# A change to a kernel

A Trainium2 kernel in Tile for eight cores. Each change is traced through the code before it is run; then its result is given, and at the end why.

## The inputs

From the reference program:

~~~python
D_MODEL = 1024
BATCH = 1
SEQ = 128
DEPTH = 1
DEC_BATCH = 1
DEC_SEQ = 1024
PAST_LEN = 128
GRID_W = 64
CHUNK = 128
D_G = 1024
G_HEADS = 8
G_DIM = D_G // G_HEADS
D_RNN = 1024
LRU_HEADS = 16
LRU_DIM = D_RNN // LRU_HEADS
CONV_W = 4
CONV_PAD_L = 2
LRU_C = 8.0
D_FF = 4 * D_MODEL
N_MOD = 6
EPS = 1e-6
SPLITS = [D_G, 2 * D_G, 2 * D_G + D_RNN, 2 * D_G + 2 * D_RNN, 2 * D_G + 2 * D_RNN + D_MODEL]
IN_COLS = 2 * D_G + 2 * D_RNN + 2 * D_MODEL
kernel_name = "hybrid_gmlp_rglru_diffusion_step"
_drawn_inputs = setup_float32
def setup_float32(seed: int = 0) -> dict:
    key = jax.random.key(0)
    ks = jax.random.split(key, 32)
    nrm = lambda k, s, sc: jax.random.normal(k, s, jnp.float32) * sc
    p_lam = jax.random.uniform(ks[20], (DEPTH, 2, D_RNN), jnp.float32, 0.9, 0.999)
    return {
        'x_prompt': nrm(ks[0], (BATCH, SEQ, D_MODEL), 1.0),
        'x_sample': nrm(ks[1], (DEC_BATCH, DEC_SEQ, D_MODEL), 1.0),
        'state_lru': nrm(ks[2], (DEC_BATCH, DEPTH, 2, D_RNN), 0.5),
        'c': nrm(ks[3], (DEC_BATCH, D_MODEL), 1.0),
        'c_ctx': nrm(ks[4], (D_MODEL,), 1.0),
        'w_ada': nrm(ks[5], (DEPTH, D_MODEL, N_MOD * D_MODEL), 0.5 * D_MODEL ** -0.5),
        'b_ada': nrm(ks[6], (DEPTH, N_MOD * D_MODEL), 0.01),
        'g_pre_mix': 1.0 + nrm(ks[7], (DEPTH, D_MODEL), 0.05),
        'g_post_mix': 1.0 + nrm(ks[8], (DEPTH, D_MODEL), 0.05),
        'g_pre_mlp': 1.0 + nrm(ks[9], (DEPTH, D_MODEL), 0.05),
        'g_post_mlp': 1.0 + nrm(ks[10], (DEPTH, D_MODEL), 0.05),
        'w_in': nrm(ks[11], (DEPTH, D_MODEL, IN_COLS), D_MODEL ** -0.5),
        'g_sgu': 1.0 + nrm(ks[12], (DEPTH, D_G), 0.05),
        'w_sp': nrm(ks[13], (DEPTH, G_HEADS, CHUNK, CHUNK), CHUNK ** -0.5),
        'b_sp': 1.0 + nrm(ks[14], (DEPTH, G_HEADS, CHUNK), 0.05),
        'conv_w': nrm(ks[15], (DEPTH, CONV_W, D_RNN), CONV_W ** -0.5),
        'conv_b': nrm(ks[16], (DEPTH, D_RNN), 0.01),
        'w_ra': nrm(ks[17], (DEPTH, 2, LRU_HEADS, LRU_DIM, LRU_DIM), LRU_DIM ** -0.5),
        'b_ra': nrm(ks[18], (DEPTH, 2, D_RNN), 0.1),
        'w_ri': nrm(ks[19], (DEPTH, 2, LRU_HEADS, LRU_DIM, LRU_DIM), LRU_DIM ** -0.5),
        'b_ri': nrm(ks[21], (DEPTH, 2, D_RNN), 0.1),
        'lam': jnp.log(p_lam) - jnp.log1p(-p_lam),
        'w_br_g': nrm(ks[22], (DEPTH, D_G, D_MODEL), D_G ** -0.5),
        'w_br_r': nrm(ks[23], (DEPTH, D_RNN, D_MODEL), D_RNN ** -0.5),
        'w_out': nrm(ks[24], (DEPTH, D_MODEL, D_MODEL), D_MODEL ** -0.5),
        'w_ff1': nrm(ks[25], (DEPTH, D_MODEL, D_FF), D_MODEL ** -0.5),
        'w_ff2': nrm(ks[26], (DEPTH, D_FF, D_MODEL), D_FF ** -0.5),
    }
def setup_float32(seed=0):
    import zlib
    import numpy as np
    out = dict(_drawn_inputs(seed))
    spreads = {}
    factors = {'state_lru': 7.429,
     'g_post_mix': 4.33,
     'g_pre_mlp': 3.628,
     'g_post_mlp': 4.108,
     'g_sgu': 7.947,
     'b_sp': 8.0,
     'b_ra': 2.868}
    for name, (base, spread) in spreads.items():
        noise = np.random.default_rng([zlib.crc32(name.encode()), seed]).standard_normal(out[name].shape)
        drawn = base * np.exp(spread * noise) if base else spread * noise
        out[name] = __import__('jax').numpy.asarray(drawn.astype(out[name].dtype))
    for name, factor in factors.items():
        out[name] = (out[name] * factor).astype(out[name].dtype)
    return out
def setup_inputs():
    return {k: jnp.asarray(v).astype(jnp.bfloat16) for k, v in setup_float32(0).items()}
~~~

## The kernel

This version passes the check below. Parts that the changes do not touch are left out, as marked.

~~~python
from contextlib import ExitStack
from concourse import mybir, bass
from concourse.libnrt import PhysicalAddress, get_dma_mask_from_physical, logical_to_physical_core_id
from concourse.masks import make_identity
BF = mybir.dt.bfloat16
F32 = mybir.dt.float32
AF = mybir.ActivationFunctionType
OP = mybir.AluOpType
ET = mybir.EngineType
AX = ("core_a", "core_b", "hbm")
EPS = 1e-6
def input_shard_spec():
    return {
        "x_prompt": (None, AX, None),
        "x_sample": (None, AX, None),
        "c": (None, AX),
        "c_ctx": (AX,),
        "w_ada": (None, AX, None),
        "state_lru": (None, None, None, AX),
        "g_sgu": (None, AX),
        "w_sp": (None, AX, None, None),
        "b_sp": (None, AX, None),
# ... lines 23 to 32 left out
def kernel(tc, ins, outs):
    nc = tc.nc
    P = 128
    NO = 144
    NH = (64, 80)
    HL = ((0, 64), (64, 144))
    FL = ((0, 96), (96, 144))
    SYNC = mybir.DependencyInfo(mybir.DependencyClass.Sync, mybir.DependencyReason.DATA)
    xp, xsamp = ins["x_prompt"][0], ins["x_sample"][0]
    out_p, out_s, out_st = outs[0][0], outs[1][0], outs[2][0, 0]
    with ExitStack() as es:
# ... lines 44 to 46 left out
        def zbank(dt=F32, name="zb"):
            return ps.tile([P, 512 if dt == F32 else 1024], dt, name=name, tag="z", bufs=6)
        def sbank(shape, dt=F32, name="sbk"):
            return ps.tile(shape, dt, name=name, tag="s", bufs=2)
        xh = big.tile([P, 4, 8, 256], BF, name="xh", tag="xt")
        xhpr = cst.tile([P, 8, P], BF, name="xhpr")
        ss_all = cst.tile([P, 8, 9], F32, name="ss_all")
        ag_all = [cst.tile([P, 8, NO], BF, name=f"ag_all{j}") for j in range(2)]
        yg_all = cst.tile([P, 8, NO], BF, name="yg_all")
        yr_all = cst.tile([P, 8, NO], BF, name="yr_all")
        h2p = [cst.tile([P, 8, n], BF, name=f"h2p{i}") for i, n in enumerate(NH)]
        fr = [cst.tile([P, 8, hi - lo], BF, name=f"fr{i}") for i, (lo, hi) in enumerate(FL)]
        st_all = cst.tile([2, 8, P], BF, name="st_all")
        tok_all = cst.tile([P, 8, 1], F32, name="tok_all")
        wbr2 = [big.tile([P, 8, 1024], BF, name=f"wb{i}") for i in range(2)]
# ... lines 62 to 64 left out
        cc = es.enter_context(tc.collective(
            replica_groups=[list(range(8))], sems=23,
            shared_outs=[t[:] for t in (xh, xhpr, ss_all, *ag_all, yg_all, yr_all, *h2p, *fr, st_all, tok_all,
                                        *wbr2)]))
        sems = list(cc.sems)
        es.enter_context(tc.manual_schedule(engines={ET.PE, ET.Activation, ET.DVE, ET.Pool, ET.SP}))
        def allgather(dst, src, sem, pat="R p f -> S p R f"):
            inc = cc.remote_dma_broadcast_einops(dst[:], src[:], remote_sem=sem, repeat=pat)
            cc.wait_inc(sem, inc, acquire=[dst[:]])
        def alltoall(dst, src, sem, pat="R p S f -> S p R f"):
            inc = cc.remote_dma_broadcast_einops(dst[:], src[:], remote_sem=sem, rearrange=pat)
            cc.wait_inc(sem, inc, acquire=[dst[:]])
        def arms():
            for arm in tc.SwitchCoreId([ET.Pool], n=128):
                me = arm.logical % 8
                def target(r):
                    pd = logical_to_physical_core_id(arm.logical - me + r, arm.node_id_4 & 1, trn_type="TRN2")
                    pa = PhysicalAddress.from_phys(pd)
                    return dict(pid=pa.pnc, routing_id=pa.rid, dma_engine_mask=get_dma_mask_from_physical(arm.pa.phys, pd))
                yield me, target
        def to_partner(dst, src, sem, **kw):
            for me, target in arms():
                cc.remote_dma(dst[:], src, remote_sem=sem, **kw, **target(me ^ 1))
            cc.wait_inc(sem, 16, acquire=[dst[:]])
        chain = []
        def bigload(out, in_, depth=3, after=None):
            d = nc.sync.dma_start(out=out, in_=in_)
            if len(chain) >= depth:
                tc.add_manual_dep(d.ins, chain[-depth].ins.name, SYNC, reason="load depth")
            if after is not None:
                tc.add_manual_dep(d.ins, after.ins.name, SYNC, reason="leave the queues to the exchange")
            chain.append(d)
        U, V, XR, GR, GA, GB = range(6)
        rvb = cst.tile([56, P], BF, name="rvb")
        rv2 = cst.tile([12, P], BF, name="rv2")
        cvb = cst.tile([P, 1], BF, name="cvb")
        rv3 = cst.tile([24, P], BF, name="rv3", tag="rvb")
        cT = cst.tile([P, 2], BF, name="cT")
        wada = ins["w_ada"][0]
        ada1 = [big.tile([P, 1024], BF, name=f"ada1{m}", tag=f"w{6 + m}") for m in range(2)]
        xo_row = big.tile([P, 1024], BF, name="xo_row", tag="th2")
        xo_pr = big.tile([P, P], BF, name="xo_pr", tag="th3")
        epst = cst.tile([P, 1], F32, name="epst")
        nc.vector.memset(epst[:], EPS)
        warm = cst.tile([P, 1], F32, name="warm")
        nc.scalar.activation(warm[:], epst[:], AF.Tanh)
        with nc.allow_non_contiguous_dma("one value per partition"):
            nc.scalar.dma_start(out=cT[:, 0:1], in_=ins["c"].rearrange("o p -> p o"))
            nc.sync.dma_start(out=xo_row[:], in_=xsamp)
            nc.scalar.dma_start(out=cT[:, 1:2], in_=ins["c_ctx"].rearrange("(p o) -> p o", o=1))
        nc.scalar.dma_start(out=xo_pr[:], in_=xp.rearrange("r (k p) -> (r k) p", p=P))
        nc.sync.dma_start(out=ada1[0][:], in_=wada[:, 0:1024])
        wsrc = ins["w_in"][0].rearrange("(k p) n -> p k n", p=P)
        win = [big.tile([P, 8, P], BF, name=f"win{m}", tag=f"w{m}") for m in range(6)]
        def load_w(m, after=None):
            bigload(win[m][:], wsrc[:, :, bass.ds(pid * 128 + m * 1024, 128)], after=after)
        nc.sync.dma_start(out=ada1[1][:], in_=wada[:, 1024:2048])
        pid = nc.sync.partition_id()
        load_w(XR)
        nc.sync.dma_start(out=rvb[0:48, :], in_=ins["b_ada"][0].rearrange("(k p) -> k p", p=P))
        nc.sync.dma_start(out=rvb[48:56, :], in_=ins["g_pre_mix"][0].rearrange("(k p) -> k p", p=P))
        nc.sync.dma_start(out=rv2[0:4, :], in_=ins["conv_w"][0])
        ada2 = big.tile([P, 4096], BF, name="ada2", tag="ada2")
        def load_br(t, nm):
            src = ins[nm][0].rearrange("(k p) n -> p k n", p=P)
            for h in range(4):
                bigload(t[:, 2 * h:2 * h + 2], src[:, 2 * h:2 * h + 2])
        def late_loads(after):
            load_w(V, after)
            with nc.allow_non_contiguous_dma("one value per partition"):
                nc.sync.dma_start(out=cvb[:], in_=ins["conv_b"].rearrange("o p -> p o"))
            for gi, nm in enumerate(("w_ra", "w_ri")):
                for h in range(2):
                    nc.sync.dma_start(out=wblk[64 * h:64 * h + 64, 2 * gi:2 * gi + 2, 64 * h:64 * h + 64],
                                      in_=ins[nm][0, :, h].rearrange("d i j -> i d j"))
            load_w(U)
            load_w(GA)
            for h in range(2):
                bigload(ada2[:, 2048 * h:2048 * h + 2048], wada[:, 2048 + 2048 * h:4096 + 2048 * h])
            load_w(GR)
            load_w(GB)
            for j, nm in enumerate(("g_post_mix", "g_pre_mlp", "g_post_mlp")):
                nc.sync.dma_start(out=rv3[8 * j:8 * j + 8, :], in_=ins[nm][0].rearrange("(k p) -> k p", p=P))
            load_br(wbg, "w_br_g")
        ident = cst.tile([P, P], BF, name="ident")
        make_identity(nc, ident[:])
        ones = cst.tile([P, P], BF, name="ones")
        nc.vector.memset(ones[:], 1.0)
        mhalf = cst.tile([P, 16], F32, name="mhalf")
        nc.vector.memset(mhalf[:], -0.5)
        quart = cst.tile([P, 1], F32, name="quart")
        nc.vector.memset(quart[:], 0.25)
        wblk = cst.tile([P, 4, P], BF, name="wblk")
        nc.vector.memset(wblk[:], 0.0)
        rowt = cst.tile([P, 256], BF, name="rowt")
        nc.vector.memset(rowt[:], 0.0)
        xrb = big.tile([P, 1158], BF, name="xrb", tag="xrb")
        nc.vector.memset(xrb[:, 0:2], 0.0)
        nc.vector.memset(xrb[:, 1026:1029], 0.0)
        nc.vector.memset(xrb[:, 1157:1158], 0.0)
        blk = big.tile([P, P], F32, name="blk", tag="L3")
        nc.gpsimd.memset(blk[:], 1.0)
        for sg, base in ((1, 0), (-1, 7)):
            nc.gpsimd.affine_select(out=blk[:], in_=blk[:], compare_op=OP.is_ge, fill=0.0, base=base,
                                    pattern=[[-8 * sg, 16], [0, 8]], channel_multiplier=sg)
        nc.gpsimd.dma_start(out=rv2[8:10, :], in_=ins["state_lru"][0, 0])
        nc.gpsimd.dma_start(out=rv2[10:12, :], in_=ins["lam"][0])
        thc = cst.tile([P, 2], F32, name="thc")
        tch = cst.tile([P, 2], F32, name="tch")
        scT = cst.tile([P, 2], BF, name="scT")
        ssx = cst.tile([P, 2], F32, name="ssx")
        sxp = cst.tile([P, 2], F32, name="sxp")
        rsx = cst.tile([P, 2], F32, name="rsx")
        junk = big.tile([P, 1024], BF, name="junk", tag="L5")
        xhr = big.tile([P, 1024], BF, name="xhr", tag="L0")
        xhp = big.tile([P, P], BF, name="xhp", tag="L1")
        nc.vector.scalar_tensor_tensor(junk[:, 0:512], xo_row[:, 0:512], 1.0 / 1024, xo_row[:, 0:512], OP.mult, OP.mult, accum_out=ssx[:, 0:1])
        nc.scalar.activation(junk[:, 512:1024], xo_row[:, 512:1024], AF.Square, scale=1.0 / 32, accum_out=ssx[:, 1:2])
        nc.scalar.activation(thc[:], cT[:], AF.Tanh, scale=0.5)
        nc.scalar.dma_start(out=rv2[4:6, :], in_=ins["b_ra"][0])
# ... lines 185 to 192 left out
        v1 = cst.tile([P, 56], F32, name="v1")
        cs = cst.tile([P, 2], F32, name="cs")
        ncs = cst.tile([P, 2], F32, name="ncs")
        def modpart(w, n, dst):
            for t in range(n):
                nc.tensor.matmul(dst[:, 2 * t:2 * t + 2], lhsT=w(t), rhs=scT[:], start=True, stop=True, skip_group_check=True)
        def keep_warm(n):
            wps = zbank()
            for _ in range(n):
                nc.tensor.matmul(wps[:, 0:P], lhsT=ident[:], rhs=ones[:], start=True, stop=True)
        xhs = big.tile([P, 4, 256], BF, name="xhs", tag="L2")
        xhps = big.tile([P, P], BF, name="xhps", tag="gu")
        xo = big.tile([P, 8, NO], BF, name="xo")
        def rows_T(rows, dst, after, between={}):
            tps = []
            for j in range(4):
                tps.append(zbank(BF))
                for kk in range(2):
                    nc.tensor.transpose(tps[j][:, 128 * kk:128 * kk + 128], rows[:, 256 * j + 128 * kk:256 * j + 128 * kk + 128], ident[:])
                if j in between:
                    between[j]()
            for j in range(4):
                d = (nc.scalar.copy if j >= 2 else nc.vector.tensor_copy)(
                    dst(j), tps[j][:, 0:256].rearrange("p (k t) -> p k t", t=128))
                after(j, d)
        def prompt_T(pr):
            tpp = zbank(BF)[:, 0:P]
            nc.tensor.transpose(tpp, pr[:], ident[:])
            return tpp.rearrange("p (r k) -> p k r", k=8)
        pm1 = zbank()
        m1p = cst.tile([P, 32], F32, name="m1p", tag="mp")
        def early_mod(h):
            for t in range(8 * h, 8 * h + 8):
                nc.tensor.matmul(pm1[:, 2 * t:2 * t + 2], lhsT=ada1[h][:, 128 * (t - 8 * h):128 * (t - 8 * h) + 128], rhs=scT[:],
                                 start=True, stop=True, skip_group_check=True)
        def send_piece(j, d):
            if j == 0:
                nc.vector.tensor_copy(m1p[:], pm1[:, 0:32])
                allgather(mod1_all, m1p, sems[0])
            allgather(xh[:, j], xhs[:, j], sems[(1, 15, 17, 18)[j]])
            if j == 0:
                nc.vector.scalar_tensor_tensor(junk[:, 0:128], xo_pr[:], 1.0 / 1024, xo_pr[:], OP.mult, OP.mult, accum_out=sxp[:, 0:1])
        early_mod(0)
        rows_T(xhr, lambda j: xhs[:, j].rearrange("p (k t) -> p k t", t=128), send_piece, {0: lambda: early_mod(1), 1: lambda: keep_warm(5)})
        keep_warm(4)
        sps_ = sbank([P, 1], name="sps_")
        nc.tensor.matmul(sps_[:], lhsT=blk[:], rhs=sxp[:, 0:1], start=True, stop=True)
        nc.vector.tensor_scalar(sxp[:, 1:2], sps_[:], EPS, None, OP.add)
        nc.gpsimd.tensor_tensor(rsx[:, 1:2], sxp[:, 1:2], mhalf[:, 0:1], OP.pow)
        tpb = sbank([P, 56], BF, "tpb")
        nc.tensor.transpose(tpb[:], rvb[:], ident[0:56, 0:56])
        nc.vector.tensor_copy(v1[:], tpb[:])
        rows_T(xo_row, lambda j: xo[:, 2 * j:2 * j + 2, 0:128], lambda j, d: None)
        nc.vector.tensor_scalar(xhp[:], xo_pr[:], rsx[:, 1:2], None, OP.mult)
        tpv2 = zbank(BF)[:, 0:12]
        nc.tensor.transpose(tpv2, rv2[:], ident[0:12, 0:12])
        keep_warm(1)
        xhp_T = prompt_T(xhp)
        xop_T = prompt_T(xo_pr)
        keep_warm(4)
        v2 = cst.tile([P, 35], F32, name="v2")
        lamt = cst.tile([P, 2], F32, name="lamt")
        convw, convb = v2[:, 24:28], v2[:, 28:29]
        hS = big.tile([P, 8, 1152], BF, name="hS", tag="hS")
        A1 = cst.tile([P, 8, 2], F32, name="A1")
        m1 = cst.tile([P, 16, 2], F32, name="m1", tag="ms")
        def modsum(dst, src, o):
            nc.vector.tensor_reduce(dst.rearrange("p n c -> p (n c)"), src.rearrange("p r n -> p n r"), mybir.AxisListType.X, OP.add)
            nc.vector.tensor_tensor(dst, dst, v1[:, o:o + dst.shape[1]].unsqueeze(2).broadcast_to(list(dst.shape)), OP.add)
        modsum(m1[:], mod1_all, 0)
        nc.vector.scalar_tensor_tensor(A1[:], m1[:, 8:16], 1.0, v1[:, 48:56].unsqueeze(2).broadcast_to([P, 8, 2]), OP.add, OP.mult)
        def modulate(j):
            for kk in range(2):
                k = 2 * j + kk
                dst, src = hS[:, k, 0:1024].rearrange("p (r t) -> p r t", t=128), xh[:, j, :, 128 * kk:128 * kk + 128]
                if kk and j < 2:
                    nc.scalar.activation(dst, src, AF.Identity, scale=A1[:, k, 0:1], bias=m1[:, k, 0:1])
                else:
                    nc.vector.tensor_scalar(dst, src, A1[:, k, 0:1], m1[:, k, 0:1], OP.mult, OP.add)
        def modulate_prompt(k, eng):
            dst = hS[:, k, 1024:1152].rearrange("p (r t) -> p r t", t=16)
            src = xhpr[:, :, 16 * k:16 * k + 16]
            if eng is nc.scalar:
                nc.scalar.activation(dst, src, AF.Identity, scale=A1[:, k, 1:2], bias=m1[:, k, 1:2])
            else:
                eng.tensor_scalar(dst, src, A1[:, k, 1:2], m1[:, k, 1:2], OP.mult, OP.add)
        PIECES = ((0, 512), (512, 1024), (1024, 1152))
        def zpiece(m, lo, hi):
            zp = zbank()
            for k in range(8):
                nc.tensor.matmul(zp[:, 0:hi - lo], lhsT=win[m][:, k, :], rhs=hS[:, k, lo:hi], start=(k == 0), stop=(k == 7))
            return zp
        W = 1155
        xr_ps = {}
        def xr_mm(j):
            for i, (lo, hi) in enumerate(PIECES[0:2]):
                if j == 0:
                    xr_ps[i] = zbank()
                for k in (2 * j, 2 * j + 1):
                    nc.tensor.matmul(xr_ps[i][:, 0:hi - lo], lhsT=win[XR][:, k, :], rhs=hS[:, k, lo:hi], start=(k == 0), stop=(k == 7))
        def xr_ev(j):
            lo, hi = PIECES[j]
            off = 2 + lo if lo < 1024 else 1029
            (nc.scalar.copy if j == 1 else nc.vector.tensor_copy)(xrb[:, off:off + hi - lo], xr_ps[j][:, 0:hi - lo])
        gv = big.tile([P, 9, P], BF, name="gv", tag="gv")
        gsq = big.tile([P, 9, P], BF, name="gsq", tag="gsq")
        ssv = cst.tile([P, 9], F32, name="ssv")
        v_ps = {}
        def v_mm(c):
            c0 = c // 4 * 4
            if c == c0:
                v_ps[c0] = zbank()
            for k in range(8):
                nc.tensor.matmul(v_ps[c0][:, 128 * (c - c0):128 * (c - c0) + 128], lhsT=hS[:, k, 128 * c:128 * c + 128],
                                 rhs=win[V][:, k, :], start=(k == 0), stop=(k == 7))
        def v_ev(c0, c1):
            nc.scalar.activation(gv[:, c0:c1], v_ps[c0][:, 0:128 * (c1 - c0)].rearrange("p (c f) -> p c f", f=P), AF.Gelu_apprx_tanh)
        dg = cst.tile([P, 4, P], BF, name="dg")
        hb = cst.tile([P, 4], F32, name="hb")
        sp = cst.tile([P, 8], F32, name="sp")
        def small_consts():
            nc.vector.tensor_copy(v2[:, 24:28], tpv2[:, 0:4])
            nc.vector.tensor_copy(v2[:, 29:35], tpv2[:, 4:10])
            nc.vector.tensor_copy(lamt[:], tpv2[:, 10:12])
            lam = lamt[:]
            nc.vector.tensor_scalar(sp[:, 0:2], lam, -1.0, None, OP.mult)
            nc.vector.tensor_tensor(sp[:, 2:4], lam, sp[:, 0:2], OP.min)
            nc.vector.tensor_scalar(hb[:], v2[:, 29:33], 0.5, None, OP.mult)
        def softplus():
            nc.scalar.activation(sp[:, 4:6], sp[:, 2:4], AF.Exp)
            nc.scalar.activation(sp[:, 6:8], sp[:, 4:6], AF.Ln, bias=1.0)
            nc.scalar.activation(warm[:], epst[:], AF.Gelu_apprx_tanh)
        def decay_consts():
            nc.vector.tensor_copy(v2[:, 28:29], cvb[:])
            nc.vector.scalar_tensor_tensor(cs[:], sp[:, 0:2], 0.0, sp[:, 6:8], OP.max, OP.add)
            nc.vector.tensor_scalar(ncs[:], cs[:], -4.0, None, OP.mult)
            nc.vector.tensor_scalar(cs[:], cs[:], -8.0, None, OP.mult)
        xsq = big.tile([P, 8, NH[0]], BF, name="xsq", tag="L4")
        s1 = big.tile([P, NH[0]], F32, name="s1", tag="rl")
        wsp = cst.tile([P, P], BF, name="wsp", tag="wsp")
        d = nc.vector.tensor_copy(xhps[:].rearrange("p (k t) -> p k t", t=16), xhp_T)
        allgather(xhpr, xhps, sems[21])
        late_loads(d)
        for j in range(4):
            modulate(j)
            xr_mm(j)
            if j == 0:
                small_consts()
                nc.vector.tensor_copy(xo[:, :, 128:144], xop_T)
                keep_warm(4)
                for k in range(4):
                    nc.gpsimd.tensor_scalar(dg[:, k], ident[:], convw[:, k:k + 1], None, OP.mult)
                nc.gpsimd.dma_start(out=wsp[:], in_=ins["w_sp"][0, 0])
                nc.gpsimd.dma_start(out=rowt[0:1, 0:128], in_=ins["b_sp"][0])
                nc.gpsimd.dma_start(out=rowt[0:1, 128:256], in_=ins["g_sgu"][:, :])
            if j == 1:
                softplus()
            if j == 3:
                for i in range(2):
                    xr_ev(i)
                decay_consts()
        xc = big.tile([P, W], BF, name="xc", tag="xc")
        GP = ((0, 511), (511, 1023), (1023, W))
        def conv(j):
            lo, hi = GP[j]
            zp = zbank()
            for k in range(4):
                nc.tensor.matmul(zp[:, 0:hi - lo], lhsT=dg[:, k], rhs=xrb[:, lo + k:hi + k], start=(k == 0), stop=(k == 3))
            if j == 1:
                nc.scalar.activation(xc[:, lo:hi], zp[:, 0:hi - lo], AF.Identity, bias=convb)
            else:
                nc.vector.tensor_scalar(xc[:, lo:hi], zp[:, 0:hi - lo], convb, None, OP.add)
        th = [big.tile([P, W], F32, name=f"th{g}", tag=f"L{2 + g}") for g in range(2)]
        th += [big.tile([P, W], BF, name=f"th{g}", tag=f"th{g}") for g in (2, 3)]
        def gate(g, j):
            lo, hi = GP[j]
            gp = zbank()
            nc.tensor.matmul(gp[:, 0:hi - lo], lhsT=wblk[:, g, :], rhs=xc[:, lo:hi], start=True, stop=True)
            nc.scalar.activation(th[g][:, lo:hi], gp[:, 0:hi - lo], AF.Tanh, bias=hb[:, g:g + 1], scale=0.5)
        v_mm(0)
        conv(0)
        conv(1)
        v_mm(1)
        for k in range(8):
            modulate_prompt(k, nc.vector if k % 2 else nc.gpsimd)
        gate(0, 0)
        gate(1, 0)
        v_mm(2)
        gate(2, 0)
        gate(3, 0)
        xr_ps[2] = zpiece(XR, 1024, 1152)
        xr_ev(2)
        v_mm(3)
        gate(0, 1)
        gate(1, 1)
        v_mm(8)
        conv(2)
        v_ev(8, 9)
        nc.scalar.activation(xsq[:], xo[:, :, 0:NH[0]], AF.Square)
        nc.gpsimd.tensor_tensor(xsq[:, 0:4], xsq[:, 0:4], xsq[:, 4:8], OP.add)
        v_mm(4)
        v_mm(5)
        gate(2, 1)
        gate(3, 1)
        v_ev(0, 4)
        v_mm(6)
        tpw = sbank([P, P], BF, "tpw")
        nc.tensor.transpose(tpw[:], wsp[:], ident[:])
        wspT = cst.tile([P, P], BF, name="wspT")
        nc.vector.tensor_copy(wspT[:], tpw[:])
        gps = sbank([P, P], name="gps")
        nc.tensor.matmul(gps[:], lhsT=ones[:], rhs=rowt[:, 128:256], start=True, stop=True)
        gbc = cst.tile([P, P], BF, name="gbc", tag="wsp")
        nc.vector.tensor_copy(gbc[:], gps[:])
        v_mm(7)
        for g in range(4):
            gate(g, 2)
        v_ev(4, 8)
        s1_ps = sbank([P, NH[0]], name="s1_ps")
        for k in range(4):
            nc.tensor.matmul(s1_ps[:], lhsT=ones[:], rhs=xsq[:, k], start=(k == 0), stop=(k == 3))
        nc.vector.tensor_copy(s1[:], s1_ps[:])
        pm2 = sbank([P, 64], name="pm2")
        modpart(lambda t: ada2[:, 128 * t:128 * t + 128], 32, pm2)
        m2p = cst.tile([P, 64], F32, name="m2p", tag="mp")
        nc.vector.tensor_tensor(gsq[:], gv[:], gv[:], OP.mult)
        nc.vector.tensor_reduce(ssv[:], gsq[:], mybir.AxisListType.X, OP.add)
        allgather(ss_all, ssv, sems[2])
        vn = big.tile([P, 9, P], BF, name="vn", tag="vn")
# ... lines 422 to 424 left out
        for d in range(2):
            nc.vector.scalar_tensor_tensor(th[2 + d][:], th[2 + d][:], 1.0, xc[:], OP.add, OP.mult)
        av = [big.tile([P, W], F32, name=f"av{d}", tag=f"L{d}") for d in range(2)]
        ty = [big.tile([P, W], F32, name=f"ty{d}", tag=f"L{4 + d}") for d in range(2)]
        ag = [big.tile([P, 8, NO], BF, name=f"ag{j}", tag=f"ag{j}") for j in range(2)]
        yg = big.tile([P, 8, NO], BF, name="yg", tag="yg")
        yr = big.tile([P, 8, NO], BF, name="yr", tag="yr")
        gu = big.tile([P, 1152], BF, name="gu", tag="gu")
        def slots(t, lo, hi):
            return t[:, lo // 128:hi // 128, 0:128] if lo < 1024 else t[:, :, 128:144]
        def pview(ap, lo):
            return ap.rearrange("p (s t) -> p s t", t=128 if lo < 1024 else 16)
        for d in range(2):
            nc.scalar.activation(ty[d][:], th[d][:], AF.Exp, bias=cs[:, d:d + 1], scale=cs[:, d:d + 1])
        for d in range(2):
            nc.scalar.activation(av[d][:], th[d][:], AF.Exp, bias=ncs[:, d:d + 1], scale=ncs[:, d:d + 1])
        sq = big.tile([P, 2, W], BF, name="sq", tag="xt")
        for d in range(2):
            nc.scalar.activation(sq[:, d], ty[d][:], AF.Sqrt, scale=-0.25, bias=quart[:])
        u_ps = []
        def raw_u(idx):
            lo, hi = PIECES[idx]
            zp = zpiece(U, lo, hi)
            u_ps.append((lo, hi, zp))
        raw_u(0)
        raw_u(1)
        raw_u(2)
        ga_ps = [zpiece(GA, lo, hi) for lo, hi in PIECES]
        rv = cst.tile([P, 9], F32, name="rv")
# ... lines 454 to 458 left out
        nc.vector.tensor_scalar(v1[:, 32:40], v1[:, 32:40], 1.0, None, OP.add)
        for lo, hi, zp in u_ps:
            nc.vector.tensor_copy(gu[:, lo:hi], zp[:, 0:hi - lo])
        for c in range(9):
            nc.vector.tensor_scalar(vn[:, c], vn[:, c], rv[:, c:c + 1], None, OP.mult)
        M4 = big.tile([P, 4, 64], F32, name="M4", tag="ggr")
        M2 = cst.tile([P, 32, 2], F32, name="M2", tag="ms")
# ... lines 466 to 470 left out
        wout = [big.tile([P, 1024], BF, name=f"wout{k}", tag=f"w{k}") for k in worder[:4]]
# ... lines 472 to 474 left out
        ff1 = big.tile([P, 8, 2048], BF, name="ff1")
# ... lines 476 to 478 left out
        def spatial(idx):
            lo, hi = PIECES[idx]
            c0, c1 = lo // 128, hi // 128
            n = c1 - c0
            zp = zbank()
            nc.tensor.matmul(zp[:, 0:128 * n], lhsT=ones[:], rhs=rowt[:, 0:128].unsqueeze(1).broadcast_to([P, n, P]), start=True, stop=False,
                             skip_group_check=True)
            for c in range(c0, c1):
                nc.tensor.matmul(zp[:, 128 * (c - c0):128 * (c - c0) + 128], lhsT=vn[:, c], rhs=wspT[:], start=False, stop=(c == c1 - 1),
                                 skip_group_check=True)
            return zp
        hv = [big.tile([P, W], BF, name=f"hv{d}", tag=f"L{2 + d}") for d in range(2)]
        def scan(d, part=None):
            a, b, h, h0 = av[d], ty[d], hv[d], v2[:, 33 + d:34 + d]
            if d == 0:
                nc.vector.tensor_tensor_scan(h[:, 0:1024], a[:, 0:1024], b[:, 0:1024], h0, OP.mult, OP.add)
                nc.vector.tensor_tensor_scan(h[:, 1027:W], a[:, 1027:W], b[:, 1027:W], 0.0, OP.mult, OP.add)
            elif part == 0:
                nc.vector.tensor_tensor_scan(h[:, 1023:511:-1], a[:, 1023:511:-1], b[:, 1023:511:-1], h0, OP.mult, OP.add)
                nc.vector.tensor_copy(hmid[:], h[:, 512:513])
            else:
                nc.vector.tensor_tensor_scan(h[:, 511::-1], a[:, 511::-1], b[:, 511::-1], hmid[:], OP.mult, OP.add)
                nc.vector.tensor_tensor_scan(h[:, W - 1:1026:-1], a[:, W - 1:1026:-1], b[:, W - 1:1026:-1], 0.0, OP.mult, OP.add)
        hmid = cst.tile([P, 1], F32, name="hmid")
        def drive(d):
            return nc.vector.scalar_tensor_tensor(ty[d][:], sq[:, d], 0.5e-6, th[2 + d][:], OP.max, OP.mult)
        drive(0)
        nc.vector.tensor_scalar(v2[:, 0:8], tpv3[:, 0:8], 0.5, None, OP.mult)
        nc.vector.tensor_copy(v2[:, 8:24], tpv3[:, 8:24])
        coef = cst.tile([P, 3, 8, 2], F32, name="coef")
        def vecb(o):
            return v2[:, o:o + 8].unsqueeze(2).broadcast_to([P, 8, 2])
        for q, o, g in ((0, 0, 0), (1, 16, 8), (2, 24, 16)):
            nc.gpsimd.tensor_tensor(coef[:, q], M2[:, o:o + 8], vecb(g), OP.mult)
        ggr = big.tile([P, 1152], BF, name="ggr", tag="ggr")
        scan(0)
        nc.scalar.activation(gu[:], gu[:], AF.Gelu_apprx_tanh)
        for idx, (lo, hi) in enumerate(PIECES):
            nc.scalar.activation(slots(ag[0], lo, hi), pview(ga_ps[idx][:, 0:hi - lo], lo), AF.Tanh, scale=0.5)
        alltoall(ag_all[0], ag[0], sems[4])
        for lo, hi in PIECES:
            zp = zpiece(GR, lo, hi)
            nc.scalar.activation(ggr[:, lo:hi], zp[:, 0:hi - lo], AF.Gelu_apprx_tanh)
        sps = [spatial(idx) for idx in range(3)]
        drive1 = drive(1)
# ... lines 524 to 529 left out
        for lo, hi in PIECES:
            zp = zpiece(GB, lo, hi)
            nc.scalar.activation(slots(ag[1], lo, hi), pview(zp[:, 0:hi - lo], lo), AF.Tanh, scale=0.5)
        nc.scalar.activation(warm[:], epst[:], AF.Sqrt)
        st2 = cst.tile([P, 2], BF, name="st2")
# ... lines 535 to 542 left out
        wout += [big.tile([P, 1024], BF, name=f"wout{k}", tag=f"w{k}") for k in worder[4:]]
        ff2 = [big.tile([P, 8, 1024], BF, name=f"ff2{h}", tag=("xt", "hS")[h]) for h in range(2)]
        src2 = ins["w_ff2"][0].rearrange("(k p) n -> p k n", p=P)
        for k in range(4, 7):
            bigload(wout[k][:], srco[:, k])
        bigload(wout[7][:], srco[:, 7], after=drive1)
        bigload(ff1[:, 1], src1[:, 1])
        for k in range(2, 8):
            bigload(ff1[:, k], src1[:, k], after=yr_op)
        for h in range(8):
            bigload(ff2[h // 4][:, 2 * (h % 4):2 * (h % 4) + 2], src2[:, 2 * h:2 * h + 2])
        cx = [big.tile([P, 8, NO], dt, name=f"cx{q}", tag=tg) for q, (dt, tg) in
              enumerate(((BF, "L4"), (BF, "L5"), (BF, "ag0"), (BF, "xc")))]
        csrc = (coef[:, 0], M2[:, 8:16], coef[:, 1], coef[:, 2])
        for q in (0, 2, 1, 3):
            nc.gpsimd.tensor_copy(cx[q][:, :, 0:128], csrc[q][:, :, 0:1].broadcast_to([P, 8, 128]))
            nc.gpsimd.tensor_copy(cx[q][:, :, 128:144], csrc[q][:, :, 1:2].broadcast_to([P, 8, 16]))
        def full(dt, name, tag):
            return big.tile([P, 8, NO], dt, name=name, tag=tag)
        TB1, TB2 = full(BF, "tb1", "L0"), full(BF, "tb2", "L1")
        X1, TT = full(BF, "x1", "L2"), full(BF, "t", "L3")
        MGT, SQ = full(BF, "mg", "gu"), full(BF, "sq", "gv")
        H2 = [big.tile([P, 8, n], BF, name=f"h2{i}", tag=("vn", "gsq")[i]) for i, n in enumerate(NH)]
        def stage(lhs, rhs, nk, n, m0, m1):
            zp = zbank()
            for m in range(m0, m1):
                for k in range(nk):
                    nc.tensor.matmul(zp[:, (m - m0) * n:(m - m0 + 1) * n], lhsT=lhs(k, m), rhs=rhs(k), start=(k == 0), stop=(k == nk - 1))
            return zp[:, 0:(m1 - m0) * n].rearrange("p (m t) -> p m t", t=n)
        def cols(w):
            return lambda k, m: w[:, k, 128 * m:128 * m + 128]
        MG = (((0, 4), (4, 8)), ((0, 4), (4, 8)))
        def branch_mm(w, src, i, m0, m1):
            lo, hi = HL[i]
            return stage(cols(w), lambda k: src[:, k, lo:hi], 8, hi - lo, m0, m1)
        def branch_ev(t, j, i, m0, m1, zv, eng=nc.vector):
            lo, hi = HL[i]
            nc.vector.scalar_tensor_tensor(t[:, m0:m1, lo:hi], ag_all[j][:, m0:m1, lo:hi], 1.0, zv, OP.add, OP.mult)
            if j:
                eng.tensor_tensor(MGT[:, m0:m1, lo:hi], TB1[:, m0:m1, lo:hi], TB2[:, m0:m1, lo:hi], OP.add)
        def branch_g(i, m0, m1):
            branch_ev(TB1, 0, i, m0, m1, branch_mm(wbg, yg_all, i, m0, m1))
        def branch_r(i, m0, m1):
            branch_ev(TB2, 1, i, m0, m1, branch_mm(wbr, yr_all, i, m0, m1))
        def ssum(lo, hi):
            sps = sbank([P, hi - lo], name="ssps")
            for m in range(8):
                nc.tensor.matmul(sps[:], lhsT=ones[:], rhs=SQ[:, m, lo:hi], start=(m == 0), stop=(m == 7))
            return sps
        def row_sd(sps, tag):
            sd = cst.tile([P, sps.shape[1]], F32, name=f"sd{tag}", tag="sd")
            nc.scalar.activation(sd[:], sps[:], AF.Sqrt, scale=1.0 / 1024, bias=epst[:])
            return sd
        def row_r(sd, tag):
            n = sd.shape[1]
            r = cst.tile([P, n], BF, name=f"rst{tag}", tag="rst", bufs=2)
            with nc.allow_low_precision("row scale, as the activations it scales"):
                nc.vector.reciprocal(r[:], sd[:])
            return r[:].unsqueeze(1).broadcast_to([P, 8, n])
        def rstd(sps, tag):
            return row_r(row_sd(sps, tag), tag)
        zo = {}
        def out_mm(i, g, k0, k1):
            (lo, hi), (m0, m1) = HL[i], MG[i][g]
            n = hi - lo
            if k0 == 0:
                zo[i, g] = zbank()
            for m in range(m0, m1):
                for k in range(k0, k1):
                    nc.tensor.matmul(zo[i, g][:, (m - m0) * n:(m - m0 + 1) * n], lhsT=wout[k][:, 128 * m:128 * m + 128], rhs=MGT[:, k, lo:hi],
                                     start=(m == m0 and k == 0), stop=(k == 7), skip_group_check=True)
            if k1 == 8:
                zo[i, g] = zo[i, g][:, 0:(m1 - m0) * n].rearrange("p (m t) -> p m t", t=n)
                nc.scalar.activation(SQ[:, m0:m1, lo:hi], zo[i, g], AF.Square, scale=0.5)
        def outproj(i, g):
            out_mm(i, g, 0, 8)
        def out_ev(i, g):
            (lo, hi), (m0, m1) = HL[i], MG[i][g]
            nc.vector.tensor_tensor(TT[:, m0:m1, lo:hi], zo[i, g], cx[0][:, m0:m1, lo:hi], OP.mult)
        def worder_k(k):
            return k
        def mid1(i, sps):
            lo, hi = HL[i]
            r = rstd(sps, f"a{i}")
            nc.vector.tensor_tensor(TT[:, :, lo:hi], TT[:, :, lo:hi], r, OP.mult)
            nc.vector.tensor_tensor(X1[:, :, lo:hi], TT[:, :, lo:hi], xo[:, :, lo:hi], OP.add)
            nc.scalar.activation(SQ[:, :, lo:hi], X1[:, :, lo:hi], AF.Square)
            nc.vector.tensor_tensor(TT[:, :, lo:hi], X1[:, :, lo:hi], cx[2][:, :, lo:hi], OP.mult)
        def mid2(i, sps):
            lo, hi = HL[i]
            r = rstd(sps, f"b{i}")
            nc.vector.tensor_tensor(TT[:, :, lo:hi], TT[:, :, lo:hi], r, OP.mult)
            nc.vector.tensor_tensor(H2[i][:], TT[:, :, lo:hi], cx[1][:, :, lo:hi], OP.add)
            to_partner(h2p[i], H2[i][:], sems[7 + i])
        ft2 = big.tile([P, 2, 16, NO], BF, name="ft2", tag="ada2")
        fto, ftp = ft2[:, 0], ft2[:, 1]
        nrl = [0]
        def ff1_group(ft, src, i, m0, m1, between=None):
            lo, hi = HL[i]
            n = hi - lo
            if between is None:
                zv = stage(cols(ff1), lambda k: src[:, k], 8, n, m0, m1)
            else:
                zp = zbank()
                for k0 in (0, 4):
                    for m in range(m0, m1):
                        for k in range(k0, k0 + 4):
                            nc.tensor.matmul(zp[:, (m - m0) * n:(m - m0 + 1) * n], lhsT=ff1[:, k, 128 * m:128 * m + 128], rhs=src[:, k],
                                             start=(m == m0 and k == 0), stop=(k == 7), skip_group_check=True)
                    if k0 == 0:
                        between()
                zv = zp[:, 0:(m1 - m0) * n].rearrange("p (m t) -> p m t", t=n)
            nrl[0] += 1
            rl = big.tile([P, m1 - m0, n], BF, name=f"rl{n}", tag=("rl", "xrb")[nrl[0] % 2])
# ... lines 657 to 681 left out
        s23 = sbank([P, 2, n0], name="s23")
        for q, src in enumerate((XT, T2)):
            for m in range(8):
                nc.tensor.matmul(s23[:, q], lhsT=ones[:], rhs=src[:, m], start=(m == 0), stop=(m == 7))
        zr1 = branch_mm(wbr, yr_all, 1, 4, 8)
        qA = cst.tile([P, n0], F32, name="qA")
# ... lines 688 to 707 left out
        tok = cst.tile([P, 1], F32, name="tok")
# ... lines 709 to 718 left out
        x1row = big.tile([P, 2, 1024], BF, name="x1row", tag="L1")
# ... lines 720 to 730 left out
        strow = cst.tile([2, P], BF, name="strow")
# ... lines 732 to 736 left out
        yrow = [big.tile([96, 1024], BF, name="yrow0", tag="th2"), big.tile([128, 512], BF, name="yrow1", tag="th3")]
# ... lines 738 to 740 left out
        fs = [big.tile([P, 8, hi - lo], BF, name=f"fs{i}", tag=("yg", "vn")[i]) for i, (lo, hi) in enumerate(FL)]
        def ff2_mm(ft, j, m0, m1, between={}):
            lo, hi = FL[j]
            n = hi - lo
            zp = zbank()
            for m in range(m0, m1):
                if m in between:
                    between[m]()
                for k in range(16):
                    nc.tensor.matmul(zp[:, (m - m0) * n:(m - m0 + 1) * n], lhsT=ff2[k // 8][:, k % 8, 128 * m:128 * m + 128], rhs=ft[:, k, lo:hi],
                                     start=(m == m0 and k == 0), stop=(k == 15), skip_group_check=True)
            return zp[:, 0:(m1 - m0) * n].rearrange("p (m t) -> p m t", t=n)
        def partner_mm(j, m0, m1, sem):
            nc.scalar.copy(fs[j][:, m0:m1], ff2_mm(ftp, j, m0, m1))
            if sem is not None:
                s0 = 0
                to_partner(fr[j][:, s0:m1], fs[j][:, s0:m1], sem, **(dict(local_sem=sems[20]) if j else {}))
        own_z = {}
        def own_mm(j, m0, m1, between={}):
            own_z[j, m0] = ff2_mm(fto, j, m0, m1, between)
        def own_ev(j, m0, m1):
            lo, hi = FL[j]
            zv = own_z[j, m0]
            if j == 0:
                zs = TB1[:, m0:m1, lo:hi]
                nc.vector.tensor_tensor(zs, zv, fr[j][:, m0:m1], OP.add)
                zv = zs
            else:
                nc.tensor.matmul(zv, lhsT=ident[:], rhs=fr[j][:, m0:m1], start=False, stop=True, skip_group_check=True)
            nc.scalar.activation(SQ[:, m0:m1, lo:hi], zv, AF.Square)
            nc.vector.tensor_tensor(GB2[:, m0:m1, lo:hi], zv, cx[3][:, m0:m1, lo:hi], OP.mult)
        def own_pe(j, ps2, m0, m1):
            lo, hi = (FL[0], (80, 144))[j]
            n = hi - lo
            sps, tp = ps2
            for o in ((0,), (0, 64))[j]:
                for m in range(m0, m1):
                    nc.tensor.matmul(sps[o:o + n, :], lhsT=SQ[:, m, lo:hi], rhs=ones[:, 0:1], start=(m == 0), stop=(m == 7),
                                     skip_group_check=True)
            for k in range(m0, m1):
                o, c = (0, k) if j == 0 else (64 * (k // 4), k % 4)
                nc.tensor.transpose(tp[o:o + n, 128 * c:128 * c + 128], GB2[:, k, lo:hi], ident[:])
        def send_rows(parts, last=None):
            for me, target in arms():
                for dst, src, sem in parts:
                    if me:
                        cc.remote_dma(dst[:, me], src, remote_sem=sem, local_sem=sems[20], **target(0))
                    else:
                        inc = sum(target(r)["dma_engine_mask"].bit_count() for r in range(1, 8))
                        cc.wait_inc(sem, inc, acquire=[dst])
                if last is not None:
                    n = target(me ^ 1)["dma_engine_mask"].bit_count() + (target(0)["dma_engine_mask"].bit_count() * 4 if me else 0)
                    cc.wait_inc(sems[20], n, acquire_for_writing=last, block_collective=True)
        def own_rows(j, ps2):
            sps, tp = ps2
            np_ = (96, 128)[j]
            r = cst.tile([P, 1], F32, name=f"rr{j}")
            nc.scalar.activation(r[0:np_, :], sps[0:np_, :], AF.Sqrt, scale=1.0 / 1024, bias=epst[0:np_, :])
            nc.vector.reciprocal(r[0:np_, :], r[0:np_, :])
            for h in range((2, 1)[j]):
                c = slice(512 * h, 512 * h + 512)
                nc.vector.scalar_tensor_tensor(yrow[j][:, c], tp[0:np_, c], r[0:np_, :], x1row[0:np_, j, c], OP.mult, OP.add)
        def give_rows(j):
            if j == 0:
                send_rows([(rows_in[0][h], yrow[0][:, 512 * h:512 * h + 512], sems[(13, 16)[h]]) for h in range(2)])
            else:
                send_rows([(rows_in[1][o], yrow[1][64 * o + 16:64 * o + 64], sems[(14, 19)[o]]) for o in range(2)],
                          [fs[1][:], yrow[0][:], yrow[1][:]])
        rows_in = [[wbr2[0][0:96, :, 512 * h:512 * h + 512] for h in range(2)],
                   [wbr2[1][64 * h + 16:64 * h + 64, :, 512 * h:512 * h + 512] for h in range(2)]]
        OS = out_s.rearrange("(r t) d -> t r d", t=128)
        OPR = out_p.rearrange("(r t) d -> t r d", t=16)
# ... lines 813 to 848 left out
~~~

## The check

Each version is built for the chip and then run in the instruction-level simulator with its race detector on. The run must end, and the outputs must be finite and agree with the reference within bounds. A version can fail by a data race, a semaphore race, a deadlock, NaN or inf, wrong values, a read of memory that it has not written, or a refusal by the build. The simulator fills memory that was never written with NaN and refuses most reads of bytes that still belong to an earlier tile. Tile gives a tile its slot at its first write; tiles of one tag take their slots in the order in which the code first writes them, while other ready work may be reordered; a deadlock over slots is found when the kernel is built.

## Change 1, to the kernel above

~~~diff
--- before.py
+++ after.py
@@ -130,13 +130,13 @@
             for h in range(4):
                 bigload(t[:, 2 * h:2 * h + 2], src[:, 2 * h:2 * h + 2])
         def late_loads(after):
-            load_w(V, after)
             with nc.allow_non_contiguous_dma("one value per partition"):
                 nc.sync.dma_start(out=cvb[:], in_=ins["conv_b"].rearrange("o p -> p o"))
             for gi, nm in enumerate(("w_ra", "w_ri")):
                 for h in range(2):
                     nc.sync.dma_start(out=wblk[64 * h:64 * h + 64, 2 * gi:2 * gi + 2, 64 * h:64 * h + 64],
                                       in_=ins[nm][0, :, h].rearrange("d i j -> i d j"))
+            load_w(V, after)
             load_w(U)
             load_w(GA)
             for h in range(2):
@@ -262,10 +262,11 @@
         modsum(m1[:], mod1_all, 0)
         nc.vector.scalar_tensor_tensor(A1[:], m1[:, 8:16], 1.0, v1[:, 48:56].unsqueeze(2).broadcast_to([P, 8, 2]), OP.add, OP.mult)
         def modulate(j):
-            for kk in range(2):
+            for h, kk in ((0, 0), (0, 1), (1, 0), (1, 1)):
                 k = 2 * j + kk
-                dst, src = hS[:, k, 0:1024].rearrange("p (r t) -> p r t", t=128), xh[:, j, :, 128 * kk:128 * kk + 128]
-                if kk and j < 2:
+                dst = hS[:, k, 512 * h:512 * h + 512].rearrange("p (r t) -> p r t", t=128)
+                src = xh[:, j, 4 * h:4 * h + 4, 128 * kk:128 * kk + 128]
+                if h and kk:
                     nc.scalar.activation(dst, src, AF.Identity, scale=A1[:, k, 0:1], bias=m1[:, k, 0:1])
                 else:
                     nc.vector.tensor_scalar(dst, src, A1[:, k, 0:1], m1[:, k, 0:1], OP.mult, OP.add)
@@ -323,7 +324,6 @@
             nc.scalar.activation(sp[:, 6:8], sp[:, 4:6], AF.Ln, bias=1.0)
             nc.scalar.activation(warm[:], epst[:], AF.Gelu_apprx_tanh)
         def decay_consts():
-            nc.vector.tensor_copy(v2[:, 28:29], cvb[:])
             nc.vector.scalar_tensor_tensor(cs[:], sp[:, 0:2], 0.0, sp[:, 6:8], OP.max, OP.add)
             nc.vector.tensor_scalar(ncs[:], cs[:], -4.0, None, OP.mult)
             nc.vector.tensor_scalar(cs[:], cs[:], -8.0, None, OP.mult)
@@ -336,21 +336,20 @@
         for j in range(4):
             modulate(j)
             xr_mm(j)
-            if j == 0:
+            if j == 2:
                 small_consts()
                 nc.vector.tensor_copy(xo[:, :, 128:144], xop_T)
-                keep_warm(4)
+            if j == 0:
                 for k in range(4):
                     nc.gpsimd.tensor_scalar(dg[:, k], ident[:], convw[:, k:k + 1], None, OP.mult)
                 nc.gpsimd.dma_start(out=wsp[:], in_=ins["w_sp"][0, 0])
                 nc.gpsimd.dma_start(out=rowt[0:1, 0:128], in_=ins["b_sp"][0])
                 nc.gpsimd.dma_start(out=rowt[0:1, 128:256], in_=ins["g_sgu"][:, :])
-            if j == 1:
-                softplus()
             if j == 3:
                 for i in range(2):
                     xr_ev(i)
-                decay_consts()
+                nc.vector.tensor_copy(v2[:, 28:29], cvb[:])
+                softplus()
         xc = big.tile([P, W], BF, name="xc", tag="xc")
         GP = ((0, 511), (511, 1023), (1023, W))
         def conv(j):
@@ -358,10 +357,7 @@
             zp = zbank()
             for k in range(4):
                 nc.tensor.matmul(zp[:, 0:hi - lo], lhsT=dg[:, k], rhs=xrb[:, lo + k:hi + k], start=(k == 0), stop=(k == 3))
-            if j == 1:
-                nc.scalar.activation(xc[:, lo:hi], zp[:, 0:hi - lo], AF.Identity, bias=convb)
-            else:
-                nc.vector.tensor_scalar(xc[:, lo:hi], zp[:, 0:hi - lo], convb, None, OP.add)
+            nc.vector.tensor_scalar(xc[:, lo:hi], zp[:, 0:hi - lo], convb, None, OP.add)
         th = [big.tile([P, W], F32, name=f"th{g}", tag=f"L{2 + g}") for g in range(2)]
         th += [big.tile([P, W], BF, name=f"th{g}", tag=f"th{g}") for g in (2, 3)]
         def gate(g, j):
@@ -369,9 +365,10 @@
             gp = zbank()
             nc.tensor.matmul(gp[:, 0:hi - lo], lhsT=wblk[:, g, :], rhs=xc[:, lo:hi], start=True, stop=True)
             nc.scalar.activation(th[g][:, lo:hi], gp[:, 0:hi - lo], AF.Tanh, bias=hb[:, g:g + 1], scale=0.5)
-        v_mm(0)
         conv(0)
         conv(1)
+        decay_consts()
+        v_mm(0)
         v_mm(1)
         for k in range(8):
             modulate_prompt(k, nc.vector if k % 2 else nc.gpsimd)
~~~

### Trace

1. The diff hunk by hunk.
- `late_loads`: `load_w(V, after)` moves behind the `cvb` load and the four `wblk` loads on the SP queue. It touches `win[V]`, `cvb`, `wblk` and `chain`.
- `modulate`: each of the eight `hS` rows of `[P, 1024]` is now produced in two halves of 512; `xh` is cut as `4 * h:4 * h + 4`; ScalarE takes only h=1, kk=1, now for all j.
- `decay_consts`: loses the copy `cvb` to `v2[:, 28:29]`.
- The j loop: `small_consts()` and the `xop_T` copy go from j=0 to j=2, `keep_warm(4)` goes away, `softplus()` goes from j=1 to j=3, the `cvb` copy stands at j=3, and `decay_consts()` leaves the loop. The `dg` products and three Pool DMAs stay at j=0.
- `conv`: the j=1 output goes to VectorE.
- After `gate`: the order becomes `conv(0)`, `conv(1)`, `decay_consts()`, `v_mm(0)`.

2. `late_loads`. Does the chain change? `chain` is appended by `bigload` only. The small loads call `nc.sync.dma_start` directly, so it is still XR, V, U, GA, and so on, and the depth dependency connects the same pairs. V still carries `after=d`, where `d` is the VectorE copy into `xhps`. That copy reads `xhp_T`, whose inputs are `xhp` and `ident`; nothing in it waits for `cvb`, `wblk` or `win[V]`. No cycle arises. The `wblk` loads follow `nc.vector.memset(wblk[:], 0.0)` in the code, a tracked write after write. The first reader, `gate(0, 0)`, comes later. Closed by that order.

3. `modulate`, shapes. For j=0, h=0, kk=0: k=0, dst `hS[:, 0, 0:512]` seen as `[P, 4, 128]`, src `xh[:, 0, 0:4, 0:128]`, also `[P, 4, 128]`. For j=1, h=1, kk=1: k=3, dst columns 512:1024, src `xh[:, 1, 4:8, 128:256]`. For j=3, h=1, kk=1: k=7, src `xh[:, 3, 4:8, 128:256]`. `xh` is `[P, 4, 8, 256]`, so every index stays inside. Is all of `hS[:, k, 0:1024]` written before `xr_mm(j)` reads it? The four pairs cover both k and both halves, and `xr_mm(j)` reads only k = 2j and 2j+1. The rank of row r sits at columns 128r, as before, since h=1 starts with r=4 at column 512. Operands are SBUF bf16 with `[P, 1]` fp32 scale and bias, legal on both engines: the Trainium skill gives ScalarE a scale and a bias as per-partition pointers. Right values.

4. The j=0 block. The remaining line is
`nc.gpsimd.tensor_scalar(dg[:, k], ident[:], convw[:, k:k + 1], None, OP.mult)`.
`convw` is `v2[:, 24:28]`, by `convw, convb = v2[:, 24:28], v2[:, 28:29]`. Who writes those bytes before this read? The tile `v2` is created as `v2 = cst.tile([P, 35], F32, name="v2")`, just ahead of `hS`, and has no tag sharing that would give an earlier writer. Its printed writers are, in code order:
- `small_consts`: `nc.vector.tensor_copy(v2[:, 24:28], tpv2[:, 0:4])` and `v2[:, 29:35]`;
- the copy of `cvb` to `v2[:, 28:29]`;
- much later `v2[:, 0:8]` and `v2[:, 8:24]`.
The lines between the creation of `v2` and the loop are all printed. `modsum`, `A1`, `modulate`, `zpiece`, `v_mm` and the rest do not write `v2`. So what `small_consts` writes is the first content of columns 24 to 27.

5. Running the new loop by hand. j=0: `modulate(0)`, `xr_mm(0)`, then `if j == 2` is false, so `small_consts` does not run. `if j == 0` is true, so four Pool products read `v2[:, 24:25]` to `v2[:, 27:28]`. j=1: only `modulate(1)` and `xr_mm(1)`. j=2: `small_consts()` writes `v2[:, 24:28]` for the first time. The read is thus two trips ahead of the write in the code.

6. Could the scheduling put the write first? Dependencies are recorded from the code's order of accesses. With the read first, the later write is a write after read: it is made to wait for the read, rather than the read for it. A reordering of ready work cannot turn this round. Moreover `v2` gets its slot only at its first write, so at the read there is no written storage belonging to it at all. Whether the build already objects or the simulator does, the fault is a read of memory that was never written. Followed to failure.

7. What would follow if the read were let through? The bytes are NaN or an earlier tile's. `dg` would then be NaN times the identity, every `conv` matmul would give NaN, and `xc` and all gates with it. That is a consequence of step 6, met later.

8. Remaining: `tpv2` and `xop_T` stay live until j=2. Does the z tag with `bufs=6` run out? Between them and the evacuation the new z banks are the transient `keep_warm(4)` before the loop, then `xr_ps[0]` and `xr_ps[1]`. Live: `tpv2`, `xop_T`, two `xr_ps`, and `xhp_T` until the `xhps` copy, five in all. The next z bank is in `conv(0)`, after j=3. No slot cycle.

9. `softplus` at j=3 reads `sp[:, 2:4]`, written at j=2; `decay_consts` after `conv(1)` reads `sp[:, 0:2]` and `sp[:, 6:8]`, both written. Outside `decay_consts`, `cs` and `ncs` are first read in printed code by the `ty` and `av` activations, far later. `hb` is written at j=2, ahead of `gate(0, 0)`.

10. `convb` is written at j=3 before `conv(0)`. The VectorE `conv(1)` reads one PSUM tensor and a `[P, 1]` SBUF scalar and writes bf16 to SBUF, which is legal. The removed `keep_warm(4)` leaves no reader, since its bank is never read.

11. Forecast. One fault, certain on every schedule: the Pool products at j=0 read `v2[:, 24:28]` before `small_consts` at j=2 has written it. NaN in the outputs would be its sequel. The other hunks close. The version should fail as a read of unwritten memory.

Verdict before the run: it reads memory that it has not written, or goes out of bounds (chance of passing: 2 in 100).

### Result

The version read memory that it had not written, or went out of bounds.

~~~text
concourse.bass_interp.WorkerFailure: Worker process crashed during simulation: 1 (exit code 1), 2 (exit code 1), 3 (exit code 1), 4 (exit code 1), 8 (exit code 1)
Worker 1 raised RuntimeError: Attempt to read data for sbuf tensor v2_301 (id: 63) accessed memory that's uninitialized
(The other workers' errors are in this exception's `raised`, and on stderr.)
~~~

## Trying a fix

Steps 4 to 6 found it: `v2_301` in the message is the tile `v2`, read through `convw` by the `dg` products at j=0, ahead of `small_consts()` at j=2. The products must follow the write of `v2[:, 24:28]`; moving them behind that call keeps the change's later constants.

~~~diff
--- before.py
+++ after.py
@@ -340,7 +340,7 @@
                 small_consts()
                 nc.vector.tensor_copy(xo[:, :, 128:144], xop_T)
-            if j == 0:
                 for k in range(4):
                     nc.gpsimd.tensor_scalar(dg[:, k], ident[:], convw[:, k:k + 1], None, OP.mult)
+            if j == 0:
                 nc.gpsimd.dma_start(out=wsp[:], in_=ins["w_sp"][0, 0])
                 nc.gpsimd.dma_start(out=rowt[0:1, 0:128], in_=ins["b_sp"][0])
~~~

The four products now follow the write of `v2[:, 24:28]` and precede `conv(0)`, their first reader. Pool issues its three loads at j=0 and then waits for `small_consts()`, which depends on neither. The z tag holds at most five live banks before `conv(0)`, against six. `softplus()` and `decay_consts()` find `sp` written, and `convb` is written before `conv(0)`. Left-out lines remain a small risk. Chance of passing: 92 in 100.

The patched version passed the check.

The pass confirms that products placed behind `small_consts()` read written weights and that no second failure showed on the simulated schedule; the patched version was not run on a chip. The patch cures the fault. It gives up the chance for the products to run during the first two trips. Calling `small_consts()` at j=0 again would also mend it, but would take back its later placement. No run tested the other hunks alone.

## Why change 1 failed

Dependencies follow the order of accesses in the code, so a later write waits for an earlier read and cannot supply it. The rule comes from the code and the stated check. In the passing kernel `small_consts()` stood ahead of the products in the same j=0 block.

A chip would be harmed too (not run): `dg` would hold stale SBUF content instead of the convolution weights, so `conv` and what depends on it would be wrong, probably with no error raised.

The trace in hindsight. The forecast was right, for the right cause. Steps 4 and 5 decided it. Step 8's conclusion stands: no slot cycle. It does not mention `pm1`, the `rows_T` banks or the unread bank of `keep_warm(1)`, but the copies that read the first two come before the loop in the code, as does the copy of `xhp_T`, which it counts. Step 6 left open whether build or simulator objects; the result settles it: the simulator did. Five workers crashed, and only worker 1's error is printed. Step 7's NaN was never reported. The patched version keeps the later placement of `small_consts`, `softplus`, `decay_consts` and the `xop_T` copy, so the closings of steps 8 and 9 are borne out.

To carry over. When a block that fills a constants tile is moved later in the code, list every reader of each column, through its aliases (`convw` for `v2[:, 24:28]`), and check that none now comes ahead of that column's first write.
